# A change to a kernel

A Trainium2 kernel in raw Bass. Each change is traced through the code before it is run; then its result is given, and at the end why.

## The inputs

From the reference program:

~~~python
D_MODEL = 1024
BATCH = 1
SEQ = 256
DEPTH = 2
N_MIXERS = 2
N_HEADS = 16
N_KV_HEADS = 4
HEAD_DIM = D_MODEL // N_HEADS
GROUP = N_HEADS // N_KV_HEADS
QKV_DIM = (N_HEADS + 2 * N_KV_HEADS) * HEAD_DIM
WINDOW = 128
BLOCK = 128
ROPE_THETA = 10000.0
CONV_WIDTH = 3
D_FF = 2816
N_SUBLAYERS = 3
N_ADA = 3 * N_SUBLAYERS
EPS = 1e-6
N_ATTN_LAYERS = (DEPTH + 1) // 2
N_CONV_LAYERS = DEPTH // 2
kernel_name = "hybrid_swa_sink_shortconv_macaron_adaln"
_drawn_inputs = setup_inputs
def setup_inputs(seed: int = 0) -> dict:
    key = jax.random.key(seed)
    ks = jax.random.split(key, 20)
    f32 = jnp.float32
    d = D_MODEL
    nrm = lambda k, shape, fan_in: jax.random.normal(k, shape, f32) * (fan_in ** -0.5)
    x = jax.random.normal(ks[0], (BATCH, SEQ, d), f32)
    c = jax.random.normal(ks[1], (BATCH, d), f32)
    positions = (jnp.arange(SEQ, dtype=jnp.int32)[None, :]
                 + jax.random.randint(ks[2], (BATCH, 1), 0, 4096, dtype=jnp.int32))
    norm_gain = 1.0 + 0.05 * jax.random.normal(ks[3], (DEPTH, N_SUBLAYERS, d), f32)
    w_ada = nrm(ks[4], (DEPTH, d, N_ADA * d), d)
    b_ada = 0.02 * jax.random.normal(ks[5], (DEPTH, N_ADA * d), f32)
    w_ffn_up = nrm(ks[6], (DEPTH, 2, d, 2 * D_FF), d)
    w_ffn_down = nrm(ks[7], (DEPTH, 2, D_FF, d), D_FF)
    attn_w_qkv = nrm(ks[8], (N_ATTN_LAYERS, d, QKV_DIM), d)
    attn_b_qkv = 0.02 * jax.random.normal(ks[9], (N_ATTN_LAYERS, QKV_DIM), f32)
    attn_q_gain = 1.0 + 0.05 * jax.random.normal(ks[10], (N_ATTN_LAYERS, HEAD_DIM), f32)
    attn_k_gain = 1.0 + 0.05 * jax.random.normal(ks[11], (N_ATTN_LAYERS, HEAD_DIM), f32)
    attn_sinks = 0.5 * jax.random.normal(ks[12], (N_ATTN_LAYERS, N_HEADS), f32)
    attn_w_o = nrm(ks[13], (N_ATTN_LAYERS, N_HEADS * HEAD_DIM, d), N_HEADS * HEAD_DIM)
    attn_b_o = 0.02 * jax.random.normal(ks[14], (N_ATTN_LAYERS, d), f32)
    conv_w_in = nrm(ks[15], (N_CONV_LAYERS, d, 3 * d), d)
    conv_w = nrm(ks[16], (N_CONV_LAYERS, CONV_WIDTH, d), CONV_WIDTH)
    conv_w_out = nrm(ks[17], (N_CONV_LAYERS, d, d), d)
    return {"x": x, "c": c, "positions": positions, "norm_gain": norm_gain,
            "w_ada": w_ada, "b_ada": b_ada, "w_ffn_up": w_ffn_up, "w_ffn_down": w_ffn_down,
            "attn_w_qkv": attn_w_qkv, "attn_b_qkv": attn_b_qkv, "attn_q_gain": attn_q_gain,
            "attn_k_gain": attn_k_gain, "attn_sinks": attn_sinks, "attn_w_o": attn_w_o,
            "attn_b_o": attn_b_o, "conv_w_in": conv_w_in, "conv_w": conv_w,
            "conv_w_out": conv_w_out}
def setup_inputs(seed=0):
    import zlib
    import numpy as np
    out = dict(_drawn_inputs(seed))
    spreads = {}
    factors = {'attn_b_qkv': 3.461,
     'attn_q_gain': 7.375,
     'attn_k_gain': 8.0,
     'attn_sinks': 38.248,
     'attn_b_o': 3.785}
    for name, (base, spread) in spreads.items():
        noise = np.random.default_rng([zlib.crc32(name.encode()), seed]).standard_normal(out[name].shape)
        drawn = base * np.exp(spread * noise) if base else spread * noise
        out[name] = __import__('jax').numpy.asarray(drawn.astype(out[name].dtype))
    for name, factor in factors.items():
        out[name] = (out[name] * factor).astype(out[name].dtype)
    return out
~~~

## The kernel

This version passes the check below. Parts that the changes do not touch are left out, as marked.

~~~python
from contextlib import ExitStack
import math
import numpy as np
import concourse.bass as bass
from concourse import mybir
from concourse.alu_op_type import AluOpType as ALU
F32 = mybir.dt.float32
F32R = mybir.dt.float32r
I32 = mybir.dt.int32
ACT = mybir.ActivationFunctionType
AX = mybir.AxisListType
P = 128
D = 1024
T = 256
KC = D // P
FF = 2816
NF = FF // P
HEADS, KV, HD = 16, 4, 64
GROUP = HEADS // KV
HALF = HD // 2
# ... lines 21 to 27 left out
N_ADA_START = 2 * KC // AC
MASKED = -3.0e38
FFN0, ATTN, FFN1, FFN2, CONV, FFN3 = range(6)
UPS = [NF, 6, NF, NF, 12, NF]
DOWNS = [NF, KC, NF, NF, KC, NF]
U0 = [sum(UPS[:n]) for n in range(6)]
# ... lines 34 to 36 left out
ADA_OF = {FFN0: (N_ADA_START, NF // 2)}
ADA_ATTN = N_ADA_START + NF // 2
ADA_OF[FFN1] = (ADA_ATTN + 1, NF // 2)
ADA_OF[FFN2] = (ADA_ATTN + 1 + NF // 2, ADA_UNITS - (ADA_ATTN + 1 + NF // 2))
# ... lines 41 to 43 left out
for _name, _n in (("gain", 6 * KC), ("b_ada", 2 * N_ADA * KC), ("conv_w", 3 * KC), ("b_o", KC),
# ... lines 45 to 49 left out
S_COLS = 3 * P
def build(nc, x_t, c_d, cols_d, pos_d, bv_d, ident_d, ones_d, heads_d, mask_d, w_ada, w_up, w_down, w_qkv, w_o,
# ... lines 52 to 56 left out
    with ExitStack() as ctx:
        def sb(name, shape, dt=F32):
            return ctx.enter_context(nc.sbuf_tensor(name, shape, dt))
        def sem(name):
            return ctx.enter_context(nc.semaphore(name))
# ... lines 62 to 75 left out
        mask = sb("mask", [P, S_COLS])
        pos = sb("pos", [P, T], I32)
        bv = sb("bv", [P, KV * HD])
        cos2 = sb("cos2", [P, 2 * T])
        sin2 = sb("sin2", [P, 2 * T])
        x = sb("x", [P, KC, T])
        sq = sb("sq", [P, KC, T])
        xs = sb("xs", [P, KC, T])
        h_hi = sb("h_hi", [P, KC, T], F32R)
        h_lo = sb("h_lo", [P, KC, T], F32R)
        ln_ms = sb("ln_ms", [P, T])
        rstd = sb("rstd", [P, T])
        a_col = sb("a_col", [P, KC])
        g_col = sb("g_col", [P, KC])
        gb_col = sb("gb_col", [P, KC])
        gate_s = sb("gate_s", [P, 2, T])
        prod = sb("prod", [P, 2, T])
        a_hi = sb("a_hi", [P, 2, T], F32R)
        a_lo = sb("a_lo", [P, 2, T], F32R)
        qk_t = sb("qk_t", [P, 2 * T])
        qk_sq = sb("qk_sq", [P, 2 * T])
        qk_n = sb("qk_n", [P, 2 * T])
        qk_c = sb("qk_c", [P, 2 * T])
# ... lines 99 to 105 stand in the diff
        m_col = sb("m_col", [P, 2, 2 * KV])
        nm_col = sb("nm_col", [P, 2, 2 * KV])
        sd_col = sb("sd_col", [P, 2, 2 * KV])
        es_col = sb("es_col", [P, 2, 2 * KV])
        su_col = sb("su_col", [P, 2, 2 * KV])
# ... lines 111 to 117 stand in the diff
        cv_y = sb("cv_y", [P, 2, T])
        acc = [ctx.enter_context(nc.psum_tensor(f"acc{n}", [P, 2 * T], F32)) for n in range(4)]
# ... lines 120 to 125 stand in the diff
        dn_in = [sem(f"dn_in{n}") for n in range(2)]
        ada_in = [sem(f"ada_in{n}") for n in range(2)]
        c_in, cols_in, pos_in, mean_w_in = sem("c_in"), sem("cols_in"), sem("pos_in"), sem("mean_w_in")
        start_in = [sem(f"start_in{n}") for n in range(2)]
        stored = sem("stored")
        up_hi_done, up_lo_done = sem("up_hi_done"), sem("up_lo_done")
        dn_hi_done, dn_lo_done = sem("dn_hi_done"), sem("dn_lo_done")
        up_done, dn_done = sem("up_done"), sem("dn_done")
        bank_done = sem("bank_done")
        c_done = sem("c_done")
        ada_step = sem("ada_step")
        mod_done = sem("mod_done")
        x_done, sq_done, mean_done, rstd_done = sem("x_done"), sem("sq_done"), sem("mean_done"), sem("rstd_done")
        ln_done, xs_done, hh_done, h_done = sem("ln_done"), sem("xs_done"), sem("hh_done"), sem("h_done")
        col_step = sem("col_step")
        gate_done, prod_done, ah_done, al_done = sem("gate_done"), sem("prod_done"), sem("ah_done"), sem("al_done")
        tab_step, tab_done = sem("tab_step"), sem("tab_done")
        biased, squared, head_mean, head_rstd, rope_step, rot_done = (sem(n) for n in (
# ... lines 144 to 151 stand in the diff
            return cols[:, lo + a:hi if n is None else lo + a + n]
        def mod_cols(layer, v):
# ... lines 154 to 159 stand in the diff
        start_halves = list(range(N_ADA_START, 2 * N_ADA_START)) + list(range(N_ADA_START))
        norm_of = {FFN0: (0, 0), ATTN: (0, 1), FFN1: (0, 2), FFN2: (1, 0), CONV: (1, 1), FFN3: (1, 2)}
        block = ctx.enter_context(nc.Block())
        @block.sync
        def _(sp):
            def load_up(ph, f, s):
                n = U0[ph] + f
                if not isinstance(n, int) or n >= 2:
                    sp.wait_ge(up_lo_done, n - 1)
                sp.dma_start(up_raw[:, s, :],
                             up_of[ph][bass.ds(first_row(ph) + f, 1), :, :].rearrange("a p n -> p (a n)")
                             ).then_inc(up_in[s], 16)
            def load_down(ph, f, s):
                n = D0[ph] + f
                if not isinstance(n, int) or n >= 2:
                    sp.wait_ge(dn_lo_done, n - 1)
                sp.dma_start(dn_raw[:, s, :],
                             down_of[ph][bass.ds(first_row(ph) + f, 1), :, :].rearrange("a p n -> p (a n)")
                             ).then_inc(dn_in[s], 16)
            def load_start(i):
                slot, landed = start_slots[i % 4]
                if i >= 4:
# ... lines 182 to 215 left out
            for kind, n in (("u", 0), ("d", 0), ("u", 1), ("u", 2), ("u", 3), ("d", 1), ("u", 4), ("u", 5), ("d", 2),
# ... lines 217 to 219 left out
                else:
                    (load_up if kind == "u" else load_down)(ATTN, n, n % 2)
# ... lines 222 to 236 left out
        @block.scalar
        def _(act):
            def round_up(n, s):
# ... lines 240 to 244 left out
                nc.scalar.activation(up_hi[:, s, :], up_raw[:, s, :], ACT.Copy).then_inc(up_hi_done, 1)
            def round_down(n, s):
# ... lines 247 to 251 left out
                nc.scalar.activation(dn_hi[:, s, :], dn_raw[:, s, :], ACT.Copy).then_inc(dn_hi_done, 1)
            def load_half(n, s):
                if isinstance(n, int) and n >= ADA_UNITS:
                    return
                if isinstance(n, int) and n == N_ADA_START:
                    act.wait_ge(ada_step, AH * (5 + s))
                else:
                    act.wait_ge(ada_step, AC * (n - 1) + AH * (s + 1))
                act.dma_start(ada_raw[:, s, :],
                              w_ada[bass.ds(2 * n + s, 1), :, :].rearrange("a p n -> p (a n)")
                              ).then_inc(ada_in[s], 16)
            def norm_table():
                nc.scalar.preload_act_table_set("natural_log_exp_and_others")
            def squares(ph):
                if ph in (FFN0, FFN3):
                    norm_table()
                for j in range(KC):
# ... lines 269 to 273 left out
                    nc.scalar.activation(sq[:, j, :], x[:, j, :], ACT.Square).then_inc(sq_done, 1)
            def scale(ph):
                act.wait_ge(mean_done, ph + 1)
                nc.scalar.activation(ln_ms[:, :], stat[:, 0:T], ACT.Ln, bias=col("eps")).then_inc(ln_done, 1)
                act.wait_ge(ln_done, ph + 1)
                nc.scalar.activation(rstd[:, :], ln_ms[:, :], ACT.Exp, scale=-0.5).then_inc(rstd_done, 1)
            def shifted(ph):
                layer, sub = norm_of[ph]
                shift = mod_cols(layer, 3 * sub)
                for j in range(KC):
# ... lines 284 to 286 left out
                    nc.scalar.activation(h_hi[:, j, :], xs[:, j, :], ACT.Identity,
# ... lines 288 to 294 left out
            def hidden(ph, f, s, last=False):
                g = FFN_NUMBER[ph] * NF + f
                act.wait_ge(up_done, U0[ph] + f + 1)
                nc.scalar.activation(gate_s[:, s, :], pair[s][:, 0:T], ACT.Silu).then_inc(gate_done, 1)
# ... lines 299 to 303 left out
                nc.scalar.activation(a_hi[:, s, :], prod[:, s, :], ACT.Copy).then_inc(ah_done, 1)
            def ffn(ph):
                first, count = ADA_OF[ph]
                def period(f, s, n):
                    hidden(ph, f, s)
                    round_up(U0[ph] + f + 2, s)
                    round_down(D0[ph] + f + 1, 1 - s)
                    if n is not None:
                        load_half(n + 1, s)
# ... lines 313 to 318 left out
                period(0, 0, first if count else None)
                if ph == FFN2:
                    load_half(first, 1)
                period(1, 1, first if count else None)
                with act.Fori(1, stop) as i:
                    period(2 * i, 0, first + i if count else None)
                    period(2 * i + 1, 1, first + i if count else None)
                for i in range(stop, last):
                    period(2 * i, 0, first + i if i < count else None)
                    period(2 * i + 1, 1, first + i if i < count else None)
                period(NF - 2, 0, first + last if count > last else None)
                hidden(ph, NF - 1, 1, last=True)
                round_up(U0[ph] + NF + 1, 1)
# ... lines 332 to 335 left out
            for t in range(2):
                nc.scalar.activation(sin2[:, t * T:(t + 1) * T], ang[:, 0, :], ACT.Sin).then_inc(tab_done, 1)
                nc.scalar.activation(cos2[:, t * T:(t + 1) * T], ang[:, 1, :], ACT.Sin, scale=-1.0,
                                     bias=col("half_pi")).then_inc(tab_done, 1)
            squares(FFN0)
            scale(FFN0)
            load_half(N_ADA_START, 0)
            load_half(N_ADA_START, 1)
            round_up(0, 0)
            shifted(FFN0)
            round_up(1, 1)
            round_down(0, 0)
            ffn(FFN0)
            def bias_square(n, b):
                act.wait_ge(up_done, U0[ATTN] + (1 if n == 0 else n + 2))
                if n >= 1:
                    act.wait_ge(rope_step, 5 * n)
                for t in range(2):
                    ins = nc.scalar.activation(qk_t[:, t * T:(t + 1) * T], pair[(0 if n == 0 else n + 1) % 2][:, t * T:(t + 1) * T],
                                               ACT.Identity, bias=b[:, t:t + 1]).then_inc(biased, 1)
                act.wait_ge(biased, 2 * n + 2)
                nc.scalar.activation(qk_sq[:, :], qk_t[:, :], ACT.Square).then_inc(squared, 1)
            def head_scale(n):
                act.wait_ge(head_mean, n + 1)
                nc.scalar.activation(qk_r[:, :], stat[:, 0:T], ACT.Ln, bias=col("eps")).then_inc(head_rstd, 1)
                act.wait_ge(head_rstd, 2 * n + 1)
                nc.scalar.activation(qk_r[:, :], qk_r[:, :], ACT.Exp, scale=-0.5).then_inc(head_rstd, 1)
# ... lines 363 to 369 stand in the diff
                                         accum_out=su_col[:, s, b * KV + g:b * KV + g + 1]).then_inc(exp_done, 1)
                if g == KV - 1:
                    nc.scalar.activation(es_col[:, s, :], sd_col[:, s, :], ACT.Exp).then_inc(exp_done, 1)
            def output(r, g):
                n = KV * r + g
                act.wait_ge(pt_ready, n + 1)
                if n >= 2:
                    act.wait_ge(pv_done, n - 1)
                nc.scalar.activation(p_t[:, g % 2, :], acc[2 + g % 2][:, 0:S_COLS], ACT.Copy).then_inc(pt_done, 1)
# ... lines 379 to 402 stand in the diff
                if r:
                    output(r - 1, 0)
                    output(r - 1, 1)
                    exps(r, 0)
                    output(r - 1, 2)
                    exps(r, 1)
                    output(r - 1, 3)
                    exps(r, 2)
                    exps(r, 3)
                else:
                    for g in range(KV):
                        exps(r, g)
# ... lines 415 to 420 stand in the diff
                round_down(D0[ATTN] + t + 2, t % 2)
            ffn(FFN1)
            ffn(FFN2)
            norm(CONV)
            round_down(D0[CONV], 0)
            for i in range(KC // 2):
                for s in range(2):
                    u = 3 * i + s
                    act.wait_ge(up_done, U0[CONV] + u + 1)
                    nc.scalar.activation(gate_s[:, s, :], pair[u % 2][:, 0:T], ACT.Copy).then_inc(cv_c, 1)
                    if i < KC // 2 - 1 or s == 0:
                        round_up(U0[CONV] + u + 2, u % 2)
                    else:
                        round_down(D0[CONV] + 2 * i, 0)
                    if s == 0 and i:
                        round_down(D0[CONV] + 2 * i - 1, 1)
                for s in range(2):
                    act.wait_ge(cv_step, 10 * i + 2 * s + 8)
                    nc.scalar.activation(o_hi[:, 2 * i + s, :], cv_y[:, s, :], ACT.Copy).then_inc(ah_done, 1)
                if i < KC // 2 - 1:
                    round_up(U0[CONV] + 3 * i + 4, (3 * i + 4) % 2)
# ... lines 442 to 444 left out
            for n in range(2):
                round_up(U0[FFN3] + n, n)
            ffn(FFN3)
        @block.vector
        def _(dve):
            def rest_up(n, s):
                if isinstance(n, int) and n >= N_UP:
                    return
                dve.wait_ge(up_hi_done, n + 1)
                nc.vector.tensor_tensor(up_lo[:, s, :], up_raw[:, s, :], up_hi[:, s, :].bitcast(F32),
                                        ALU.subtract).then_inc(up_lo_done, 1)
            def rest_down(n, s):
# ... lines 457 to 459 left out
                nc.vector.tensor_tensor(dn_lo[:, s, :], dn_raw[:, s, :], dn_hi[:, s, :].bitcast(F32),
                                        ALU.subtract).then_inc(dn_lo_done, 1)
            def ada_sum(slot, at, k, before):
# ... lines 463 to 465 left out
                nc.vector.tensor_tensor_reduce(out=w, in0=w, in1=c_row[:, :], scale=1.0, scalar=0.0,
                                               op0=ALU.mult, op1=ALU.add,
                                               accum_out=ada_out[:, AH * at + k:AH * at + k + 1]).then_inc(ada_step, 1)
            def keep(at, chunk, done):
                dve.wait_ge(ada_step, AH * done)
                nc.vector.tensor_tensor(mod[:, bass.ds(chunk, AH)], ada_out[:, AH * at:AH * (at + 1)],
                                        cols[:, bass.ds(COLS["b_ada"][0] + chunk, AH)], ALU.add
                                        ).then_inc(mod_done, AH)
            def ada_half(n, s):
                dve.wait_ge(ada_in[s], 16 * (n - 1))
                for k in range(AH):
                    ada_sum(ada_raw[:, s, :], s, k, 2 * n + s)
                keep(s, AC * n + AH * s, 2 * n + s + 1)
            small = [0]
            def column(ins):
                ins.then_inc(col_step, 1)
                small[0] += 1
                dve.wait_ge(col_step, small[0])
            def scale_column(ph):
                layer, sub = norm_of[ph]
                column(nc.vector.scalar_tensor_tensor(
                    out=a_col[:, :], in0=mod_cols(layer, 3 * sub + 1), scalar=1.0,
                    in1=col("gain", (3 * layer + sub) * KC, KC), op0=ALU.add, op1=ALU.mult))
# ... lines 489 to 491 left out
            def gate_column(ph):
                layer, sub = norm_of[ph]
                dve.wait_ge(mod_done, (layer * N_ADA + 3 * sub + 3) * KC)
                column(nc.vector.tensor_scalar(g_col[:, :], mod_cols(layer, 3 * sub + 2),
                                               0.5 if ph in FFN_NUMBER else 1.0, None, ALU.mult))
            def add_output(ph):
                for j in range(KC):
# ... lines 499 to 502 left out
                    nc.vector.scalar_tensor_tensor(out=x[:, j, :], in0=acc[j // 2][:, (j % 2) * T:(j % 2 + 1) * T],
                                                   scalar=g_col[:, j:j + 1], in1=x[:, j, :],
                                                   op0=ALU.mult, op1=ALU.add).then_inc(x_done, 1)
            def scale_chunk(ph, j):
                nc.vector.scalar_tensor_tensor(out=xs[:, j, :], in0=x[:, j, :], scalar=a_col[:, j:j + 1],
                                               in1=rstd[:, :], op0=ALU.mult, op1=ALU.mult).then_inc(xs_done, 1)
# ... lines 509 to 512 left out
            def shifted_rest(ph, j):
# ... lines 514 to 517 left out
                nc.vector.scalar_tensor_tensor(out=h_lo[:, j, :], in0=xs[:, j, :],
                                               scalar=mod_cols(layer, 3 * sub)[:, j:j + 1],
                                               in1=h_hi[:, j, :].bitcast(F32), op0=ALU.add,
                                               op1=ALU.subtract).then_inc(h_done, 1)
# ... lines 522 to 528 left out
            def hidden(ph, f, s):
                g = FFN_NUMBER[ph] * NF + f
                dve.wait_ge(gate_done, g + 1)
                nc.vector.tensor_tensor(prod[:, s, :], gate_s[:, s, :], pair[s][:, T:2 * T], ALU.mult).then_inc(prod_done, 1)
                dve.wait_ge(ah_done, AH0[ph] + f + 1)
                nc.vector.tensor_tensor(a_lo[:, s, :], prod[:, s, :], a_hi[:, s, :].bitcast(F32),
                                        ALU.subtract).then_inc(al_done, 1)
            def ffn(ph, rest_first=False, then=None):
                first, count = ADA_OF[ph]
# ... lines 538 to 541 left out
                def period(f, s, n):
                    hidden(ph, f, s)
                    if isinstance(f, int) and f == 0 and PENDING_HALF[ph] is not None:
                        ada_half(PENDING_HALF[ph], 1)
                    if n is not None:
                        ada_half(n, s)
                    rest_up(U0[ph] + f + 2, s)
                    rest_down(D0[ph] + f + 1, 1 - s)
                last = NF // 2 - 1
                period(0, 0, first if count else None)
                period(1, 1, first if count else None)
                with dve.Fori(1, min(last, count) if count else last) as i:
                    period(2 * i, 0, first + i if count else None)
                    period(2 * i + 1, 1, first + i if count else None)
                for f in range(2 * min(last, count) if count else 2 * last, 2 * last):
                    period(f, f % 2, None)
                period(NF - 2, 0, first + last if count > last else None)
                gate_column(ph)
# ... lines 560 to 563 left out
                rest_up(U0[ph] + NF + 1, 1)
# ... lines 565 to 575 left out
            def angle(ins):
                ins.then_inc(tab_step, 1)
                steps[0] += 1
                dve.wait_ge(tab_step, steps[0])
            angle(nc.vector.tensor_scalar(ang[:, 0, :], pos[:, :], col("inv_freq"), None, ALU.mult))
            angle(nc.vector.tensor_scalar(ang[:, 1, :], ang[:, 0, :], 1 / two_pi, magic, ALU.mult, ALU.add))
            angle(nc.vector.tensor_scalar(ang[:, 1, :], ang[:, 1, :], magic, None, ALU.subtract))
            for part in (part1, part2, part3):
                angle(nc.vector.scalar_tensor_tensor(out=ang[:, 0, :], in0=ang[:, 1, :], scalar=-part, in1=ang[:, 0, :],
                                                     op0=ALU.mult, op1=ALU.add))
            pi = float(np.nextafter(np.float32(math.pi), np.float32(0)))
            angle(nc.vector.tensor_scalar(ang[:, 0, :], ang[:, 0, :], pi, -pi, ALU.min, ALU.max))
            angle(nc.vector.scalar_tensor_tensor(out=ang[:, 1, :], in0=ang[:, 0, :], scalar=-1.0, in1=ang[:, 0, :],
                                                 op0=ALU.mult, op1=ALU.max))
# ... lines 590 to 602 left out
            scaled(FFN0)
            rest_up(0, 0)
            for i in (6, 7):
                start_half(i)
                for j in range(AH * (i - 6), AH * (i - 5)):
                    shifted_rest(FFN0, j)
            for j in range(2 * AH, KC):
                shifted_rest(FFN0, j)
            rest_up(1, 1)
            rest_down(0, 0)
            ffn(FFN0, then=(ATTN, N_ADA_START + 8))
            rope = [0]
            def rotate(n, gain, dst):
                def step(ins):
                    ins.then_inc(rope_step, 1)
                    rope[0] += 1
                dve.wait_ge(head_rstd, 2 * n + 2)
                for t in range(2):
                    step(nc.vector.scalar_tensor_tensor(out=qk_n[:, t * T:(t + 1) * T], in0=qk_t[:, t * T:(t + 1) * T],
                                                        scalar=gain[:, t:t + 1], in1=qk_r[:, :],
                                                        op0=ALU.mult, op1=ALU.mult))
                dve.wait_ge(rope_step, rope[0])
# ... lines 625 to 645 stand in the diff
                s = r % 2
                dve.wait_ge(exp_done, 9 * r + 9)
                column(nc.vector.tensor_tensor(de_col[:, s, :], su_col[:, s, :], es_col[:, s, :], ALU.add))
                column(nc.vector.reciprocal(ri_col[:, s, :], de_col[:, s, :]))
                for g in range(KV):
                    for b in range(2):
                        e = probs[:, s, g, 0:P] if b == 0 else probs[:, s, g, P:S_COLS]
                        nc.vector.tensor_scalar(e, e, ri_col[:, s, b * KV + g:b * KV + g + 1], None,
                                                ALU.mult).then_inc(norm_done, 1)
# ... lines 655 to 692 stand in the diff
                rest_down(D0[ATTN] + t + 2, t % 2)
            add_output(ATTN)
            ffn(FFN1, then=(FFN2, 22))
            ffn(FFN2, rest_first=True, then=(CONV, ADA_OF[FFN3][0]))
            norm(CONV)
            rest_down(D0[CONV], 0)
            for i in range(KC // 2):
                def conv(s):
                    j = 2 * i + s
                    u = cv_u[:, s, :]
                    dve.wait_ge(cv_c, j + 1)
                    n = 10 * i + 5 * s
                    nc.vector.tensor_tensor(u[:, 2:2 + T], gate_s[:, s, :], pair[(3 * i + s) % 2][:, T:2 * T],
                                            ALU.mult).then_inc(cv_in, 1)
                    dve.wait_ge(cv_in, j + 1)
                    for w in range(3):
                        tap = col("conv_w", w * KC + j, 1)
                        if w == 0:
                            nc.vector.tensor_scalar(prod[:, s, :], u[:, 0:T], tap, None, ALU.mult).then_inc(cv_step, 1)
                        else:
                            dve.wait_ge(cv_step, n0[0])
                            nc.vector.scalar_tensor_tensor(out=prod[:, s, :], in0=u[:, w:w + T], scalar=tap,
                                                           in1=prod[:, s, :], op0=ALU.mult, op1=ALU.add).then_inc(cv_step, 1)
# ... lines 716 to 718 left out
                rest_up(U0[CONV] + 3 * i + 2, (3 * i + 2) % 2)
                if i:
                    rest_down(D0[CONV] + 2 * i - 1, 1)
                conv(1)
                if i < KC // 2 - 1:
                    rest_up(U0[CONV] + 3 * i + 3, (3 * i + 3) % 2)
                dve.wait_ge(up_done, U0[CONV] + 3 * i + 3)
                dve.wait_ge(cv_step, n0[0])
                for s in range(2):
                    nc.vector.tensor_tensor(cv_y[:, s, :], prod[:, s, :], pair[(3 * i + 2) % 2][:, s * T:(s + 1) * T],
                                            ALU.mult).then_inc(cv_step, 2)
                    n0[0] += 2
                for s in range(2):
                    dve.wait_ge(ah_done, AH0[CONV] + 2 * i + s + 1)
                    nc.vector.tensor_tensor(o_lo[:, 2 * i + s, :], cv_y[:, s, :], o_hi[:, 2 * i + s, :].bitcast(F32),
                                            ALU.subtract).then_inc(al_done, 1)
                if i < KC // 2 - 1:
                    rest_up(U0[CONV] + 3 * i + 4, (3 * i + 4) % 2)
                if i:
                    rest_down(D0[CONV] + 2 * i, 0)
            rest_down(D0[CONV] + KC - 1, 1)
            gate_column(CONV)
            prepare(FFN3, ADA_UNITS)
            rest_up(U0[FFN3], 0)
# ... lines 743 to 748 stand in the diff
            def three(out, w_hi, w_lo, m_hi, m_lo, start, stop):
                nc.tensor.matmul(out, w_hi, m_hi, start=start, stop=False, skip_group_check=True)
                nc.tensor.matmul(out, w_hi, m_lo, start=False, stop=False, skip_group_check=True)
                return nc.tensor.matmul(out, w_lo, m_hi, start=False, stop=stop, skip_group_check=True)
            def up(ph, f, s, first=False):
                pe.wait_ge(up_lo_done, U0[ph] + f + 1)
                for k in range(KC):
                    if first:
                        pe.wait_ge(hh_done, ph * KC + k + 1)
                        for c in range(2):
                            at = (2 * k + c) * P
                            for w in (up_hi, up_lo):
                                nc.tensor.matmul(pair[s][:, c * T:(c + 1) * T], w[:, s, at:at + P], h_hi[:, k, :],
                                                 start=k == 0 and c == 0 and w is up_hi, stop=False,
                                                 skip_group_check=True)
                        pe.wait_ge(h_done, ph * KC + k + 1)
                    for c in range(2):
                        at = (2 * k + c) * P
                        if first:
                            ins = nc.tensor.matmul(pair[s][:, c * T:(c + 1) * T], up_hi[:, s, at:at + P], h_lo[:, k, :],
                                                   start=False, stop=k == KC - 1, skip_group_check=True)
                            continue
                        ins = three(pair[s][:, c * T:(c + 1) * T], up_hi[:, s, at:at + P], up_lo[:, s, at:at + P],
                                    h_hi[:, k, :], h_lo[:, k, :], k == 0 and c == 0, k == KC - 1)
                ins.then_inc(up_done, 1)
            def square_sum(ph, j):
                pe.wait_ge(sq_done, ph * KC + j + 1)
                ins = nc.tensor.matmul(stat[:, 0:T], mean_w[:, :], sq[:, j, :], start=j == 0, stop=j == KC - 1)
                if j == KC - 1:
                    ins.then_inc(mean_done, 1)
            def down(n, s, m_hi, m_lo, first=False, last=False, then=None):
                pe.wait_ge(dn_lo_done, n + 1)
                for j in range(KC):
                    ins = three(acc[j // 2][:, (j % 2) * T:(j % 2 + 1) * T], dn_hi[:, s, j * P:(j + 1) * P],
                                dn_lo[:, s, j * P:(j + 1) * P], m_hi, m_lo, first and j % 2 == 0, last)
                    if last and j % 2 and j < KC - 1:
                        ins.then_inc(bank_done, 1)
                    if last and j == KC - 1:
                        ins.then_inc(dn_done, 1)
                    if then is not None and j >= SQUARES_FROM:
                        square_sum(then, j - SQUARES_FROM)
                if not last:
                    ins.then_inc(dn_done, 1)
                if then is not None:
                    for j in range(KC - SQUARES_FROM, KC):
                        square_sum(then, j)
            def ffn(ph, then=None):
# ... lines 796 to 804 left out
                down_f(0, 0, first=True)
# ... lines 806 to 809 left out
                    down_f(2 * i, 0)
                up_f(NF - 2, 0)
                down_f(NF - 3, 1)
                up_f(NF - 1, 1)
                down_f(NF - 2, 0)
                down_f(NF - 1, 1, last=True, then=then)
            pe.wait_ge(mean_w_in, 16)
            for j in range(KC):
                square_sum(FFN0, j)
            ffn(FFN0, then=ATTN)
            pe.wait_ge(consts_in, 16 * N_CONST_DMAS)
            def head_norm(n):
                pe.wait_ge(squared, n + 1)
                if n:
                    pe.wait_ge(head_rstd, 2 * n - 1)
                for t in range(2):
                    ins = nc.tensor.matmul(stat[:, 0:T], head_w[:, :], qk_sq[:, t * T:(t + 1) * T],
                                           start=t == 0, stop=t == 1)
                ins.then_inc(head_mean, 1)
            def scores(r):
                pe.wait_ge(rot_done, r + 2)
                q = q_rot[:, r % 2, :]
# ... lines 832 to 843 stand in the diff
                n = KV * r + g
                pe.wait_ge(norm_done, 2 * n + 2)
                if n >= 2:
                    pe.wait_ge(pt_done, n - 1)
                for c in range(3):
                    ins = nc.tensor.transpose(acc[2 + g % 2][:, c * P:(c + 1) * P],
                                              probs[:, r % 2, g, c * P:(c + 1) * P], ident[:, :])
                ins.then_inc(pt_ready, 1)
            def weigh(r, g):
                n = KV * r + g
# ... lines 854 to 865 stand in the diff
                turn(r, 0)
                for g in range(KV):
                    if g + 1 < KV:
                        turn(r, g + 1)
                    weigh(r, g)
            up(ATTN, 0, 0, True)
            pe.wait_ge(up_lo_done, U0[ATTN] + 2)
            for b in range(2):
                for k in range(KC):
                    at = 2 * k * P
                    blk = slice(b * P, (b + 1) * P)
                    out = pair[1][:, b * T:(b + 1) * T]
                    nc.tensor.matmul(out, h_hi[:, k, blk], up_hi[:, 1, at:at + T], start=k == 0, stop=False,
                                     skip_group_check=True)
                    nc.tensor.matmul(out, h_lo[:, k, blk], up_hi[:, 1, at:at + T], start=False, stop=False,
                                     skip_group_check=True)
                    ins = nc.tensor.matmul(out, h_hi[:, k, blk], up_lo[:, 1, at:at + T], start=False, stop=k == KC - 1,
                                           skip_group_check=True)
                if b == 0:
                    head_norm(0)
            ins.then_inc(up_done, 1)
            pe.wait_ge(biased, 2)
            up(ATTN, 2, 0)
            pe.wait_ge(v_done, 2)
            up(ATTN, 3, 1)
            head_norm(1)
            pe.wait_ge(biased, 4)
            up(ATTN, 4, 0)
            for r in range(GROUP):
# ... lines 895 to 897 left out
                if r == 0:
                    pe.wait_ge(biased, 6)
                    up(ATTN, 5, 1)
# ... lines 901 to 903 left out
            pe.wait_ge(masked, KV * GROUP)
            pe.wait_ge(pt_done, KV * GROUP)
            for t in range(KC):
                pe.wait_ge(ol_done, t + 1)
                down(D0[ATTN] + t, t % 2, o_hi[:, t, :], o_lo[:, t, :], first=t == 0, last=t == KC - 1,
# ... lines 909 to 911 left out
            def down_pair(i):
                for s in range(2):
                    t = 2 * i + s
                    pe.wait_ge(al_done, AH0[CONV] + t + 1)
                    down(D0[CONV] + t, s, o_hi[:, t, :], o_lo[:, t, :], first=t == 0, last=t == KC - 1,
# ... lines 917 to 932 left out
def kernel(x, c, positions, norm_gain, w_ada, b_ada, w_ffn_up, w_ffn_down, attn_w_qkv, attn_b_qkv,
# ... lines 934 to 939 left out
    bq = np.asarray(attn_b_qkv)[0, :HEADS * HD].reshape(KV, GROUP, 2, HALF)
    bk = np.asarray(attn_b_qkv)[0, HEADS * HD:(HEADS + KV) * HD].reshape(KV, 2, HALF)
    v_at = (HEADS + KV) * HD
    def per_half(g):
        return np.broadcast_to(np.asarray(g)[0].reshape(1, 2, HALF).transpose(0, 2, 1), (KV, HALF, 2)).reshape(P, 2)
    sinks = np.asarray(attn_sinks)[0].reshape(KV, GROUP).transpose(1, 0)
    sinks = np.broadcast_to(sinks[None, :, None, :], (P, GROUP, 2, KV)).reshape(P, -1)
    inv = (f32(10000.0) ** (-np.arange(0, HD, 2, dtype=f32) / f32(HD))).astype(f32)
    parts = {
        "gain": chunks(norm_gain), "b_ada": chunks(b_ada), "conv_w": chunks(conv_w), "b_o": chunks(attn_b_o),
# ... lines 950 to 956 left out
    mask = np.zeros((P, S_COLS), f32)
# ... lines 958 to 961 left out
    wq = w_qkv[:, :, :HEADS * HD].reshape(KC, P, KV, GROUP, 2, HALF).transpose(3, 1, 0, 4, 2, 5).reshape(GROUP, P, UP)
    wk = w_qkv[:, :, HEADS * HD:v_at].reshape(KC, P, KV, 2, HALF).transpose(1, 0, 3, 2, 4).reshape(1, P, UP)
# ... lines 964 to 967 left out
    arrays = {
# ... lines 969 to 975 left out
        "heads_d": np.kron(np.eye(KV, dtype=f32), np.full((HALF, HALF), 1 / HD, f32)),
# ... lines 977 to 981 left out
        "w_o_d": np.asarray(attn_w_o)[0].reshape(2, 2, GROUP, HD, D).transpose(2, 0, 1, 3, 4).reshape(KC, P, D),
# ... lines 983 to 992 left out
~~~

## The check

Each version is built for the chip and then run in the instruction-level simulator with its race detector on. The run must end, and the outputs must be finite and agree with the reference within bounds. A version can fail by a data race, a semaphore race, a deadlock, NaN or inf, wrong values, a read of memory that it has not written, or a refusal by the build. The simulator fills memory that was never written with NaN and refuses most reads of bytes that still belong to an earlier tile.

## Change 1, to the kernel above

~~~diff
--- before.py
+++ after.py
@@ -99,7 +99,7 @@
         qk_s = sb("qk_s", [P, 2 * T])
         ang = qk_c[:, :].rearrange("p (a t) -> p a t", a=2)
         qk_r = sb("qk_r", [P, T])
-        k_rot = sb("k_rot", [P, 2 * T])
+        k_rot = xs
         q_rot = sb("q_rot", [P, 2, 2 * T])
         v_sb = sb("v_sb", [P, 2, KV * HD])
         probs = sb("probs", [P, 2, KV, S_COLS])
@@ -111,7 +111,6 @@
         de_col = sb("de_col", [P, 2, 2 * KV])
         ri_col = sb("ri_col", [P, 2, 2 * KV])
         p_t = sb("p_t", [P, 2, S_COLS])
-        o_f = sq
         o_hi = sb("o_hi", [P, KC, T], F32R)
         o_lo = sb("o_lo", [P, KC, T], F32R)
         cv_u = sb("cv_u", [P, 2, 2 + T])
@@ -120,6 +119,7 @@
         pair = [ctx.enter_context(nc.psum_tensor(f"pair{n}", [P, 2 * T], F32)) for n in range(2)]
         stat = ctx.enter_context(nc.psum_tensor("stat", [P, 2 * T], F32))
         aux = ctx.enter_context(nc.psum_tensor("aux", [P, 2 * T], F32))
+        o_bank = (aux, pair[0])
         consts_in = sem("consts_in")
         x_in = sem("x_in")
         up_in = [sem(f"up_in{n}") for n in range(2)]
@@ -144,8 +144,9 @@
             "biased", "squared", "head_mean", "head_rstd", "rope_step", "rot_done"))
         v_done, scored, masked, soft_step, exp_done, norm_done = (sem(n) for n in (
             "v_done", "scored", "masked", "soft_step", "exp_done", "norm_done"))
-        shift_done, pt_ready, pt_done, pv_done, of_done, oh_done, ol_done = (sem(n) for n in (
-            "shift_done", "pt_ready", "pt_done", "pv_done", "of_done", "oh_done", "ol_done"))
+        pt_ready, pt_done, pv_done, oh_done, ol_done = (sem(n) for n in (
+            "pt_ready", "pt_done", "pv_done", "oh_done", "ol_done"))
+        k_zero = sem("k_zero")
         cv_c, cv_in, cv_step, cv_pad = sem("cv_c"), sem("cv_in"), sem("cv_step"), sem("cv_pad")
         def col(name, a=0, n=None):
             lo, hi = COLS[name]
@@ -154,6 +155,7 @@
             at = (layer * N_ADA + v) * KC
             return mod[:, at:at + KC]
         N_CONST_DMAS = 4
+        SOFT = 2 * KV + 3
         start_slots = [(ada_raw[:, 0, :], ada_in[0]), (ada_raw[:, 1, :], ada_in[1]),
                        (dn_raw[:, :, :].rearrange("p k t -> p (k t)"), start_in[0]),
                        (probs[:, :, :, :].rearrange("p a g n -> p (a g n)")[:, 0:AH * D], start_in[1])]
@@ -363,7 +365,7 @@
             def exps(r, g):
                 s = r % 2
                 if g == 0:
-                    act.wait_ge(soft_step, 5 * r + 5)
+                    act.wait_ge(soft_step, SOFT * (r + 1))
                 for b in range(2):
                     e = probs[:, s, g, 0:P] if b == 0 else probs[:, s, g, P:S_COLS]
                     nc.scalar.activation(e, e, ACT.Exp, bias=nm_col[:, s, b * KV + g:b * KV + g + 1],
@@ -379,24 +381,20 @@
                 if g % 2:
                     t = 2 * r + g // 2
                     act.wait_ge(pv_done, n + 1)
-                    nc.scalar.activation(o_f[:, t, :], aux[:, 0:T], ACT.Copy).then_inc(of_done, 1)
-                    act.wait_ge(of_done, t + 1)
-                    nc.scalar.activation(o_hi[:, t, :], o_f[:, t, :], ACT.Copy).then_inc(oh_done, 1)
+                    nc.scalar.activation(o_hi[:, t, :], o_bank[t % 2][:, 0:T], ACT.Copy).then_inc(oh_done, 1)
             norm(ATTN)
             round_down(D0[ATTN], 0)
             bias_square(0, col("b_k"))
             round_up(U0[ATTN] + 2, 0)
             head_scale(0)
-            load_half(ADA_ATTN, 1)
             round_up(U0[ATTN] + 3, 1)
             round_down(D0[ATTN] + 1, 1)
             bias_square(1, col("b_q", 0, 2))
             round_up(U0[ATTN] + 4, 0)
-            load_half(ADA_ATTN + 1, 0)
+            load_half(ADA_ATTN, 1)
             head_scale(1)
             round_up(U0[ATTN] + 5, 1)
             bias_square(2, col("b_q", 2, 2))
-            load_half(ADA_ATTN + 1, 1)
             for r in range(GROUP):
                 if r < GROUP - 1:
                     head_scale(r + 2)
@@ -415,6 +413,7 @@
                 if r < GROUP - 2:
                     bias_square(r + 3, col("b_q", 2 * r + 4, 2))
                     round_up(U0[ATTN] + r + 6, r)
+                    load_half(ADA_ATTN + 1, r)
             for g in range(KV):
                 output(GROUP - 1, g)
             for t in range(KC - 1):
@@ -625,21 +624,31 @@
                 step(nc.vector.tensor_tensor(qk_c[:, :], qk_n[:, :], cos2[:, :], ALU.mult))
                 step(nc.vector.tensor_tensor(qk_s[:, :], qk_n[:, :], sin2[:, :], ALU.mult))
                 dve.wait_ge(rope_step, rope[0])
-                step(nc.vector.tensor_tensor(dst[:, 0:T], qk_c[:, 0:T], qk_s[:, T:2 * T], ALU.subtract))
-                nc.vector.tensor_tensor(dst[:, T:2 * T], qk_c[:, T:2 * T], qk_s[:, 0:T], ALU.add).then_inc(rot_done, 1)
+                if dst is not k_rot:
+                    step(nc.vector.tensor_tensor(dst[:, 0:T], qk_c[:, 0:T], qk_s[:, T:2 * T], ALU.subtract))
+                    nc.vector.tensor_tensor(dst[:, T:2 * T], qk_c[:, T:2 * T], qk_s[:, 0:T], ALU.add).then_inc(rot_done, 1)
+                    return
+                dve.wait_ge(k_zero, 1)
+                for g in range(KV):
+                    rows = slice(g * HALF, (g + 1) * HALF)
+                    first = nc.vector.tensor_tensor(k_rot[rows, g, :], qk_c[rows, 0:T], qk_s[rows, T:2 * T], ALU.subtract)
+                    second = nc.vector.tensor_tensor(k_rot[rows, KV + g, :], qk_c[rows, T:2 * T], qk_s[rows, 0:T], ALU.add)
+                step(first)
+                second.then_inc(rot_done, 1)
             def softmax_columns(r):
                 s = r % 2
                 for g in range(KV):
                     dve.wait_ge(scored, KV * r + g + 1)
                     nc.vector.scalar_tensor_tensor(out=probs[:, s, g, :], in0=acc[g % 2][:, 0:S_COLS], scalar=HD ** -0.5,
                                                    in1=mask[:, :], op0=ALU.mult, op1=ALU.add).then_inc(masked, 1)
-                dve.wait_ge(masked, KV * r + KV)
-                nc.vector.tensor_reduce(m_col[:, s, 0:KV], probs[:, s, :, 0:P], AX.X, ALU.max).then_inc(soft_step, 1)
-                nc.vector.tensor_reduce(m_col[:, s, KV:2 * KV], probs[:, s, :, P:S_COLS], AX.X, ALU.max).then_inc(soft_step, 1)
-                dve.wait_ge(soft_step, 5 * r + 2)
+                    dve.wait_ge(masked, KV * r + g + 1)
+                    nc.vector.tensor_reduce(m_col[:, s, g:g + 1], probs[:, s, g, 0:P], AX.X, ALU.max).then_inc(soft_step, 1)
+                    nc.vector.tensor_reduce(m_col[:, s, KV + g:KV + g + 1], probs[:, s, g, P:S_COLS], AX.X,
+                                            ALU.max).then_inc(soft_step, 1)
+                dve.wait_ge(soft_step, SOFT * r + 2 * KV)
                 sink = col("sinks", r * 2 * KV, 2 * KV)
                 nc.vector.tensor_tensor(m_col[:, s, :], m_col[:, s, :], sink, ALU.max).then_inc(soft_step, 1)
-                dve.wait_ge(soft_step, 5 * r + 3)
+                dve.wait_ge(soft_step, SOFT * r + 2 * KV + 1)
                 nc.vector.tensor_scalar(nm_col[:, s, :], m_col[:, s, :], -1.0, None, ALU.mult).then_inc(soft_step, 1)
                 nc.vector.tensor_tensor(sd_col[:, s, :], sink, m_col[:, s, :], ALU.subtract).then_inc(soft_step, 1)
             def normalise(r):
@@ -655,38 +664,39 @@
             def rest_outputs(r):
                 for t in (2 * r, 2 * r + 1):
                     dve.wait_ge(oh_done, t + 1)
-                    nc.vector.tensor_tensor(o_lo[:, t, :], o_f[:, t, :], o_hi[:, t, :].bitcast(F32),
+                    nc.vector.tensor_tensor(o_lo[:, t, :], o_bank[t % 2][:, 0:T], o_hi[:, t, :].bitcast(F32),
                                             ALU.subtract).then_inc(ol_done, 1)
             norm(ATTN)
             dve.wait_ge(consts_in, 16 * N_CONST_DMAS)
             rest_down(D0[ATTN], 0)
             rest_up(U0[ATTN] + 2, 0)
-            ada_half(ADA_ATTN - 1, 1)
             rotate(0, col("k_gain"), k_rot)
+            rest_up(U0[ATTN] + 3, 1)
             dve.wait_ge(up_done, U0[ATTN] + 2)
             for b in range(2):
                 nc.vector.tensor_tensor(v_sb[:, b, :], pair[1][:, b * T:(b + 1) * T], bv[:, :], ALU.add).then_inc(v_done, 1)
-            rest_up(U0[ATTN] + 3, 1)
+            ada_half(ADA_ATTN - 1, 1)
+            rest_up(U0[ATTN] + 4, 0)
             rest_down(D0[ATTN] + 1, 1)
-            ada_half(ADA_ATTN, 0)
-            rest_up(U0[ATTN] + 4, 0)
             rotate(1, col("q_gain"), q_rot[:, 0, :])
             rest_up(U0[ATTN] + 5, 1)
-            ada_half(ADA_ATTN, 1)
-            gate_column(ATTN)
-            column(nc.vector.tensor_tensor(gb_col[:, :], mod_cols(0, 5), col("b_o"), ALU.mult))
-            for j in range(KC):
-                ins = nc.vector.tensor_scalar(x[:, j, :], x[:, j, :], gb_col[:, j:j + 1], None, ALU.add)
-            column(ins)
             for r in range(GROUP):
                 softmax_columns(r)
                 if r < GROUP - 1:
                     rotate(r + 2, col("q_gain"), q_rot[:, (r + 1) % 2, :])
+                if r < 2:
+                    ada_half(ADA_ATTN, r)
                 if r in (1, 2):
                     rest_up(U0[ATTN] + r + 5, (r + 5) % 2)
                 if r:
                     rest_outputs(r - 1)
                 normalise(r)
+                if r == 2:
+                    gate_column(ATTN)
+                    column(nc.vector.tensor_tensor(gb_col[:, :], mod_cols(0, 5), col("b_o"), ALU.mult))
+                    for j in range(KC):
+                        ins = nc.vector.tensor_scalar(x[:, j, :], x[:, j, :], gb_col[:, j:j + 1], None, ALU.add)
+                    column(ins)
             rest_outputs(GROUP - 1)
             prepare(FFN1, ADA_ATTN + 1)
             for t in range(KC - 1):
@@ -743,6 +753,10 @@
             add_output(CONV)
             rest_up(U0[FFN3] + 1, 1)
             ffn(FFN3, rest_first=True)
+        @block.gpsimd
+        def _(pool):
+            pool.wait_ge(h_done, (ATTN + 1) * KC)
+            nc.gpsimd.memset(k_rot[:, :, :], 0.0).then_inc(k_zero, 1)
         @block.tensor
         def _(pe):
             SQUARES_FROM = 5
@@ -832,12 +846,11 @@
                 for g in range(KV):
                     if KV * r + g >= 2:
                         pe.wait_ge(masked, KV * r + g - 1)
-                    rows = slice(g * HALF, (g + 1) * HALF)
                     for b in range(2):
                         out = acc[g % 2][:, b * P:S_COLS if b else P]
                         for t in range(2):
-                            ins = nc.tensor.matmul(out, q[rows, t * T + b * P:t * T + (b + 1) * P],
-                                                   k_rot[rows, t * T:t * T + (b + 1) * P],
+                            ins = nc.tensor.matmul(out, q[:, t * T + b * P:t * T + (b + 1) * P],
+                                                   k_rot[:, t * KV + g, 0:(b + 1) * P],
                                                    start=t == 0, stop=t == 1)
                     ins.then_inc(scored, 1)
             def turn(r, g):
@@ -854,12 +867,13 @@
                 pe.wait_ge(pt_done, n + 1)
                 if n == 0:
                     pe.wait_ge(v_done, 2)
-                if g % 2 == 0 and n:
-                    pe.wait_ge(of_done, n // 2)
+                t = n // 2
+                if g % 2 == 0 and t >= 2:
+                    pe.wait_ge(ol_done, t - 1)
                 rows = slice((g % 2) * HD, (g % 2 + 1) * HD)
                 for b, c, start, stop in ((0, 0, True, True), (0, 1, True, False), (1, 2, False, True)):
                     q = 0 if c == 0 else P
-                    ins = nc.tensor.matmul(aux[rows, q:q + P], v_sb[:, b, g * HD:(g + 1) * HD],
+                    ins = nc.tensor.matmul(o_bank[t % 2][rows, q:q + P], v_sb[:, b, g * HD:(g + 1) * HD],
                                            p_t[:, g % 2, c * P:(c + 1) * P], start=start, stop=stop)
                 ins.then_inc(pv_done, 1)
             def heads(r):
~~~

### Trace

1. Hunks in order.
 - `k_rot = xs`: the [P, 2T] buffer becomes an alias of [P, 8, 256].
 - `o_f = sq` is dropped.
 - `o_bank = (aux, pair[0])`.
 - `shift_done` and `of_done` go; `k_zero` comes.
 - `SOFT = 2 * KV + 3` = 11.
 - ACT: `exps` threshold; `output` rounds straight from PSUM; three `load_half` calls move.
 - DVE: `rotate` gains a k branch; the maxima are per g; `rest_outputs` reads `o_bank`; `rest_up` and `ada_half` are reordered; the gate/bias block moves to r == 2.
 - GPSIMD: a memset of `k_rot`.
 - PE: `scores` contracts all 128 partitions; `weigh` writes `o_bank[t % 2]` and waits on `ol_done`.

2. Is `xs` free when the memset starts? `pool.wait_ge(h_done, (ATTN + 1) * KC)` is 16, two norms of 8 chunks. `h_done` comes from `shifted_rest`, which reads both `xs` and `h_hi`. Its wait on `hh_done` is in lines left out (514 to 517), but its operand `h_hi` is what ACT makes from `xs`. At 16 the ATTN uses of `xs` are over. The memset touches SBUF only, which GPSIMD may write.

3. Can k values land before the zeros? `dve.wait_ge(k_zero, 1)` stands before the g loop. Slices [rows, g] and [rows, 4+g] take starts 0, 32, 64, 96; both inputs and the output share a quadrant, so the two-quadrant hang that the Trainium skill's VectorE page describes has no such instruction here. The inputs follow `dve.wait_ge(rope_step, rope[0])` at 4. `step(first)` makes 5, matching `5 * n` in `bias_square`. `rot_done` sits on the last `second`; only that one and `first` of g = 3 carry increments. VectorE is a strict FIFO, and each change of g changes the start quadrant, so instructions of the earlier g have finished by then; within g = 3, `second` follows `first` in the pipe. PE waits `rot_done` at r+2 = 2 for r = 0, which is the still later increment of `rotate(1)`. Zeros reach PE through `k_zero`, DVE and `rot_done`.

4. Does the full contraction give the same scores? Index t*4+g holds half t of head g, in rows 32g to 32g+31 only; the other 96 rows are zero, and `q_rot` is finite on all 128 partitions. Shapes: q [128, 128]; k [128, 128] for b = 0 and [128, 256] for b = 1; output columns 0:128 and 128:384. Start/stop pairs close before the next group opens in that bank. Values agree.

5. Who next overwrites `xs`? `scale_chunk(FFN1, j)` on DVE, after `softmax_columns(3)` has waited `scored` 16. PE's last read of `k_rot` is covered.

6. Softmax counts: per r, 4×2 maxima + 1 + 1 + 1 = 11. r = 0 waits at 8 and 9, exps at 11; r = 1 at 19, 20, 22; r = 3 at 41, 42, 44. Each reduction waits `masked` 4r+g+1 first, so its probs are written. Reuse of slot 0 at r = 2: the readers of `nm_col` and `sd_col` were ACT at r = 0, and `normalise(0)` waited `exp_done` 9. All eight `m_col` columns are written before the sink max reads them.

7. Is `pair[0]` idle when `weigh(0, 2)` writes it? `up(ATTN, 4, 0)` fills it and `bias_square(3)` reads it in ACT's r = 0 pass. `weigh(0, 2)` waits `pt_done` 3, raised by `output(0, 2)` in ACT's r = 1 pass. ACT is FIFO and `bias_square(3)` waits `biased` 8 itself, so the read is over. Later ATTN ups use `pair[1]` only (f = 5).

8. Bank conflicts between PE, ACT and DVE. Tile t is read by ACT after `pv_done` n+1 with n odd, then by DVE after `oh_done` t+1. PE returns to the same bank at t+2 with `pe.wait_ge(ol_done, t - 1)` under the new t: at t = 2 it waits 1, tile 0; at t = 3 it waits 2, tile 1; at t = 7 it waits 6, tile 5. The PSUM page requires a guard per bank and quadrant; this guards the whole bank. The odd head continues in a bank nobody reads yet. Next writer of `pair[0]` is FFN1's up, after PE has waited `ol_done` 8 in the `down` loop. The three matmuls per head keep starts True, True, False on 0:128, 128:256, 128:256; the start on the second clears bits but nothing later accumulates into the first. The subtract in `rest_outputs` has one PSUM input, which the engine allows.

9. Could the new `ol_done` wait close a cycle? `weigh(r, 0)` follows `turn(r, 0)`, which needs `norm_done` from `normalise(r)`; DVE issues `rest_outputs(r - 1)` before that, and its `ol_done` reaches 2r. Needed are 2r-1 and 2r. `rest_outputs(r - 1)` itself needs ACT's `output(r - 1, ...)`, which depends on turns of r-1. Lines 895 to 897 and 901 to 903 are left out, but the wait is already met wherever they place `heads`.

10. Adaptive halves. `start_halves` has 2*N_ADA_START entries and the start code runs to i = 7, so N_ADA_START = 4, AC = 4, AH = 2; ADA_ATTN = 15. FFN0 leaves half (14, 1) pending and (15, 0) loaded. ACT's `load_half(15, 1)` waits 4·14+4 = 60, reached by DVE's `ada_half(14, 1)`. DVE before that needs `rotate(0)` (ACT `head_scale(0)`), `rest_up(3)` (ACT `round_up(3)`) and `up_done` for v; all ACT parts precede the load. Then `load_half(16, 0)` waits 62, from `ada_half(15, 0)` in DVE's r = 0; that needs only `head_scale(2)` from ACT, issued earlier in the same pass. `load_half(16, 1)` waits 64, from r = 1. Orders of halves per slot, and so the `16 * (n - 1)` thresholds, are unchanged.

11. `rest_up(3)` now precedes the v adds: PE's `up(ATTN, 3, 1)` still waits `v_done` 2 before touching `pair[1]`, and v waits no result of f = 3. `rest_up(4)` precedes `rest_down(D0+1)`: ACT reaches `round_up(4)` after `bias_square(1)`, needing `rope_step` 5 and f = 2 complete. SP's u4 needs `up_lo_done` through f = 2 and u5 through f = 3; both arrive.

12. Gate block at r = 2: `gate_column(ATTN)` waits `mod_done` 48, long met; `x` has no reader in the score loop and `add_output(ATTN)` follows. `prepare(FFN1)` needs chunks to 64, made by unit 15 at r = 0 and 1. `column` keeps its counter in program order.

13. Left names: `o_f`, `of_done` and `shift_done` have no printed use left. `sq` is simply idle until FFN1's squares. SBUF use falls by one buffer of 2 KiB per partition.

14. Weighing: no count, bank or alias fails to close. The riskiest access is `weigh` writing `pair[0]`, closed by `pt_done` after `bias_square(3)` and by `pe.wait_ge(ol_done, t - 1)`; next is the memset of `xs`, closed by the `h_done` 16 wait and `k_zero`. The remaining doubt lies in lines left out. The forecast is a pass.

Verdict before the run: it passes the check (chance of passing: 88 in 100).

### Result

The version passed the check.

## Why change 1 passed

A near version failed with a data race:

~~~text
PsumBankConflict: PSUM bank conflict (core 0): DVE READ(aux) and the earlier PE WRITE(aux) both use PSUM bank 7, partitions 0-31, and nothing orders them: the earlier instruction is PE instruction #1949 and engine DVE is only synchronized with PE instructions through #1943.
Prior Instruction I-3622 :  PE Matmult out=[dt.float32@aux_set+384:[[512, 64], [1, 128]]] in=[dt.float32@p_t_set+256:[[768, 128], [1, 128]], dt.float32@v_sb_set+384:[[512, 128], [1, 64]]] start_tensor_calc=False stop_tensor_calc=True tile_size=(128, 64) tile_position=(0, 0)  update:S[pv_done]++1
[cut]
~~~

From that version to this one:

~~~diff
--- before.py
+++ after.py
@@ -120,4 +120,5 @@
         stat = ctx.enter_context(nc.psum_tensor("stat", [P, 2 * T], F32))
         aux = ctx.enter_context(nc.psum_tensor("aux", [P, 2 * T], F32))
+        o_bank = (aux, pair[0])
         consts_in = sem("consts_in")
         x_in = sem("x_in")
@@ -381,5 +382,5 @@
                     t = 2 * r + g // 2
                     act.wait_ge(pv_done, n + 1)
-                    nc.scalar.activation(o_hi[:, t, :], aux[:, t % 2 * T:(t % 2 + 1) * T], ACT.Copy).then_inc(oh_done, 1)
+                    nc.scalar.activation(o_hi[:, t, :], o_bank[t % 2][:, 0:T], ACT.Copy).then_inc(oh_done, 1)
             norm(ATTN)
             round_down(D0[ATTN], 0)
@@ -664,5 +665,5 @@
                 for t in (2 * r, 2 * r + 1):
                     dve.wait_ge(oh_done, t + 1)
-                    nc.vector.tensor_tensor(o_lo[:, t, :], aux[:, t % 2 * T:(t % 2 + 1) * T], o_hi[:, t, :].bitcast(F32),
+                    nc.vector.tensor_tensor(o_lo[:, t, :], o_bank[t % 2][:, 0:T], o_hi[:, t, :].bitcast(F32),
                                             ALU.subtract).then_inc(ol_done, 1)
             norm(ATTN)
@@ -873,5 +874,5 @@
                 for b, c, start, stop in ((0, 0, True, True), (0, 1, True, False), (1, 2, False, True)):
                     q = 0 if c == 0 else P
-                    ins = nc.tensor.matmul(aux[rows, t % 2 * T + q:t % 2 * T + q + P], v_sb[:, b, g * HD:(g + 1) * HD],
+                    ins = nc.tensor.matmul(o_bank[t % 2][rows, q:q + P], v_sb[:, b, g * HD:(g + 1) * HD],
                                            p_t[:, g % 2, c * P:(c + 1) * P], start=start, stop=stop)
                 ins.then_inc(pv_done, 1)
~~~

The place most likely to break is the two-tile output buffer: PE starts tile t while DVE may still read tile t-1 for `o_lo`. PE's guard, `pe.wait_ge(ol_done, t - 1)`, only proves tile t-2 finished. That suffices because `o_bank = (aux, pair[0])` puts neighbouring tiles in different banks, and `o_bank[t % 2]` is used by ACT, DVE and PE alike.

The near version kept the same guard but put both tiles into halves of `aux`. Its [P, 2 * T] fp32 row is 2048 bytes, one bank. The named matmul writes `aux_set+384`, that is T + P, from `v_sb_set+384` (b = 1, g = 2): the even head of an odd tile. DVE's clock stops at #1943. Three transposes of `turn` and three matmuls of `weigh` make #1949, so the DVE read is likely the preceding even tile's subtract, in other columns of bank 7.

The deciding rule is in the message and the PSUM page: unordered accesses by two engines conflict by bank and quadrant, whatever the columns. `pair[0]` is free by then, since `weigh(0, 2)` waits `pt_done` 3, which ACT issues after `bias_square(3)`. In the kernel before the change, PE waited `of_done` and DVE read `o_f` in SBUF.

The trace in hindsight. The forecast was right. Step 8 decided it: PE returns to a bank at t+2, the waits are 1, 2 and 6 for t = 2, 3 and 7, and the guard covers "the whole bank". Step 7 correctly frees `pair[0]`. Step 2 rested partly on `shifted_rest`'s left-out wait, step 9 did not see the placement of `heads` but argued that its wait is met wherever it stands, and step 10 inferred AC = 4 and AH = 2 from the start loop because their definitions are left out. The pass settles those doubts for the simulator; nothing here was run on a chip.

To carry over. When a PSUM buffer is split in two so that PE can write one tile while another engine reads the other, check that the tiles lie in different banks (or quadrants), and that the guard on reuse covers the last reader of that same bank.
